# A change to a kernel

A Trainium2 kernel in raw Bass. Each change is traced through the code before it is run; then its result is given, and at the end why.

## The inputs

From the reference program:

~~~python
D_MODEL = 1024
BATCH = 1
SEQ = 256
DEPTH = 2
GRID_W = 64
CTX_LEN = 256
D_SSM = 512
SSM_GROUP = 16
N_SSM_GROUPS = D_SSM // SSM_GROUP
SSM_STATE = 64
D_CONV = 512
CONV_WIDTH = 31
CONV_PAD = CONV_WIDTH // 2
D_MIX = D_SSM + D_CONV
D_IN = D_SSM + 2 * D_CONV
D_FF = 2816
N_EXPERTS = 8
TOP_K = 2
D_FF_EXPERT = 2816
N_MOD = 6
EPS = 1e-6
DT_MIN = 1e-3
DT_MAX = 1e-1
kernel_name = "hybrid_s5_conformer_moe_dit"
~~~

The reference program's inputs, by name, type and shape:

~~~text
x: float32 [1, 256, 1024]
c: float32 [1, 1024]
ctx: float32 [1, 256, 1024]
c_ctx: float32 [1024]
w_ada: float32 [2, 1024, 6144]
b_ada: float32 [2, 6144]
g_pre_mix: float32 [2, 1024]
g_post_mix: float32 [2, 1024]
g_pre_ffn: float32 [2, 1024]
g_post_ffn: float32 [2, 1024]
w_in: float32 [2, 1024, 1536]
ssm_lam_re: float32 [2, 2, 32, 64]
ssm_lam_im: float32 [2, 2, 32, 64]
ssm_log_dt: float32 [2, 2, 32]
ssm_b_re: float32 [2, 2, 32, 64, 16]
ssm_b_im: float32 [2, 2, 32, 64, 16]
ssm_c_re: float32 [2, 2, 32, 16, 64]
ssm_c_im: float32 [2, 2, 32, 16, 64]
ssm_d: float32 [2, 512]
ssm_w_glu: float32 [2, 512, 512]
ssm_b_glu: float32 [2, 512]
conv_w: float32 [2, 31, 512]
conv_b: float32 [2, 512]
conv_ln_g: float32 [2, 512]
conv_ln_b: float32 [2, 512]
w_out: float32 [2, 1024, 1024]
ffn_w_gate: float32 [1, 1024, 2816]
ffn_w_up: float32 [1, 1024, 2816]
ffn_w_down: float32 [1, 2816, 1024]
moe_w_router: float32 [1, 1024, 8]
moe_b_router: float32 [1, 8]
moe_w_gate: float32 [1, 8, 1024, 2816]
moe_w_up: float32 [1, 8, 1024, 2816]
moe_w_down: float32 [1, 8, 2816, 1024]
~~~

## The kernel

This version passes the check below. Parts that the changes do not touch are left out, as marked.

~~~python
from contextlib import ExitStack
import concourse.bass as bass
from concourse import mybir
ALU = mybir.AluOpType
ACT = mybir.ActivationFunctionType
AX_X = mybir.AxisListType.X
F32 = mybir.dt.float32
I32 = mybir.dt.int32
U32 = mybir.dt.uint32
P = 128
HP = 64
TWO_PI = 6.283185307179586
# ... lines 13 to 18 left out
def hybrid_backbone(nc, x, c, ctx_in, c_ctx, w_ada, b_ada, g_pre_mix, g_post_mix, g_pre_ffn, g_post_ffn, w_in,
# ... lines 20 to 22 left out
    _, S, D = x.shape
    T = 2 * S
# ... lines 25 to 39 left out
    NE = router_w.shape[2]
# ... lines 41 to 45 left out
    with ExitStack() as stack:
        sems = {}
        def sem(name):
            if name not in sems:
                sems[name] = stack.enter_context(nc.semaphore(name))
            return sems[name]
        def sb(name, shape, dt=F32):
            return stack.enter_context(nc.sbuf_tensor(name, shape, dt))
        hT = sb("hT", [P, KC, T])
# ... lines 55 to 60 left out
        ps = stack.enter_context(nc.psum_tensor("ps", [P, 8, 512], F32))
# ... lines 62 to 93 left out
        NH = NE // 2
        NW = 1
        NM_ = NH - NW
        TP = P // 4
# ... lines 98 to 101 left out
        hs = view(5376, [2, D], "b f")
        hTs = view(7424, [2, 8, P], "b t s")
        last_u = view(7424, [4, 512], "q n")
        yH = view(9472, [D], "n")
        yL = view(10496, [512], "n")
        Gt = view(11008, [NE + NM_, S], "r t")
        htok = view(13824, [2, D], "i n")
        arow = view(15872, [D], "n")
# ... lines 110 to 116 left out
        ident = sb("ident", [P, P])
        ones = sb("ones", [P, P])
        before = sb("before", [P, P])
        eyeh = sb("eyeh", [P, GH])
        eps_t = sb("eps_t", [P, 1])
# ... lines 122 to 145 left out
        yB = sg[:, 0, :]
# ... lines 147 to 169 left out
        mine = sb("mine", [P, 2, 2])
        who = sb("who", [P, NE])
        who_i = sb("who_i", [P, NE], I32)
        who2_i = sb("who2_i", [P, NE], I32)
        far = sb("far", [P, 2])
# ... lines 175 to 181 stand in the diff
        root_tick = sb("root_tick", [P, 1])
        rowsT = spare[:, 3200:3712]
        eye2 = spare[:, 3712:3776]
        dgs = dg[:].rearrange("p a (b x) -> p (a b) x", b=2)
        def table(l, h, qq, d):
            if qq == 0:
                return Fq[:, d]
            if h and l:
                v = apad[:, :, 0, 0:S] if d == 0 else aT[:, MC:KC, 0:S]
# ... lines 191 to 200 left out
        assert sorted(ORDER) == list(range(CW))
        MT = MC - 1
        OWN_TAPS = [(16, 23), (10, 14)]
        def exchanged(l, m):
            return aT[:, MC + m, LAT if l else ALL].rearrange("p (i t) -> p i t", t=S)
# ... lines 206 to 225 left out
        NU = 2 * D
# ... lines 227 to 282 left out
            return LAT if n > 4 else ALL
        def streams(cs):
            return [(1, LAT)] if cs == LAT else [(0, slice(0, S)), (1, LAT)]
        flat_pad = apad[:].rearrange("p m i t -> p (m i t)")[:, 0:2 * D]
        ftok = flat_pad.rearrange("p (i n) -> p i n", i=2)
# ... lines 288 to 295 stand in the diff
            return items[i][0] < NW
        def width(i):
            return CHUNK[items[i][1]][1]
        def parts(i):
            return 2 if big(i) else 1
        def piece(i, j):
# ... lines 302 to 304 left out
            if j:
                return 2, w // 2, TP * (w // 256), 4
            return w // 256, 0, P, 0
        def hidden(i):
            w = width(i)
            if heavy(i):
                return [(slice(0, P), 0, 0, w)]
            if not big(i):
                return [(slice(0, P), 0, 0, w // 2)]
            if w == 1024:
                return [(slice(0, P), 0, 0, 768)]
            return [(slice(0, P), 0, 0, w // 2), (slice(0, TP * (w // 256)), 512, w // 2, 256)]
        NBUF = 12
        gate_end, down_end, up_end, turned = [], [], [], []
        n_blocks = n_parts = 0
        for i in range(NI):
            n_blocks += KC // 2
            gate_end.append(n_blocks)
            if i:
                n_blocks += width(i - 1) // 256
                down_end.append(n_blocks)
            n_blocks += KC // 2
            up_end.append(n_blocks)
            n_parts += parts(i)
            turned.append(n_parts)
        n_blocks += width(NI - 1) // 256
        down_end.append(n_blocks)
# ... lines 332 to 340 left out
        def result(q):
            return hT[:, 2 * q:2 * q + 2, 0:S]
        def quarter_of(v):
            return v.rearrange("p (k t) -> p k t", t=S)
# ... lines 345 to 364 left out
        def _(sp):
# ... lines 366 to 412 left out
            def experts(ph, by_rank):
                n, expert = ph * n_blocks, {}
                def load(n, i, src):
                    if n >= NBUF:
                        sp.wait_ge(sem("block_used"), n - NBUF + 1)
                    first = n - ph * n_blocks < NBUF
                    if first and n % NBUF == NBUF - 1:
                        sp.wait_ge(sem("gates_turned"), 5 * ph + 4)
# ... lines 421 to 451 left out
            for q in range(4):
                tt, g = divmod(q, 2)
                sp.wait_ge(sem("rows_out"), q + 1)
                sp.dma_start(out[0, tt * P:(tt + 1) * P, 512 * g:512 * g + 512], result(q)).then_inc(sem("out_done"), 16)
            sp.wait_ge(sem("out_done"), 64)
        @block.gpsimd
        def _(pool):
# ... lines 459 to 464 left out
            pool.memset(ident[:], 0.0).then_inc(n, 1)
            pool.memset(ones[:], 1.0).then_inc(n, 1)
            pool.memset(eps_t[:], EPS).then_inc(n, 1)
# ... lines 468 to 496 left out
        def _(act):
# ... lines 498 to 515 left out
            for k in range(KC):
                act.wait_ge(sem("x_turned"), k + 1)
                act.activation(hT[:, k, :], ps[:, 3 + k % 4, :], ACT.Copy).then_inc(sem("x_copied"), 1)
# ... lines 519 to 525 left out
            def copy_w(l, h, qq, banks):
                n = quarter(l, h, qq)
                for i in range(4):
                    act.wait_ge(sem("w_turned"), 4 * n + i + 1)
                    act.activation(Wst[:, i // 2, i % 2, 4 * qq:4 * qq + 4, :],
                                   ps[:, banks[i], :].rearrange("p (q x) -> p q x", q=4), ACT.Copy).then_inc(sem("w_copied"), 1)
            def spread_b(l, h, qq):
                for i in range(4):
                    d, r_ = i // 2, i % 2
                    b = Bb[:, r_, d, HQ * h + 4 * qq:HQ * h + 4 * qq + 4, :].rearrange("p q (s h) -> p q s h", s=1)
                    act.activation(table(l, h, qq, d)[:, r_].rearrange("p q (s h) -> p q s h", h=GH),
                                   b.broadcast_to([P, 4, CL, GH]), ACT.Copy).then_inc(sem("b_spread"), 1)
            def copy_u(l, i):
# ... lines 539 to 551 left out
                act.activation(dst[HP:P], src[:, 1], ACT.Copy).then_inc(sem(f"u_copied{l}"), 1)
# ... lines 553 to 559 left out
            def exchange(l, m):
                act.wait_ge(sem(f"gated{l}"), MC)
                for a in range(2):
                    to, fr = slice(HP * (1 - a), HP * (1 - a) + HP), slice(HP * a, HP * a + HP)
                    act.activation(exchanged(l, m)[to], apad[fr, m, l:2, PAD:PAD + S], ACT.Copy).then_inc(sem("exchanged"), 1)
# ... lines 565 to 580 left out
            def norm(n, src, ready):
                cs = norm_cols(n)
                for k in range(KC):
# ... lines 584 to 587 left out
                    act.activation(sq[:, i % 2, cs], src(k), ACT.Square, scale=D ** -0.5).then_inc(sem("sq_ready"), 1)
# ... lines 589 to 597 left out
            def root(n):
                cs = norm_cols(n)
                act.wait_ge(sem("sq_used"), KC * n + KC)
                act.activation(std[:, cs], ps[:, 6, cs], ACT.Sqrt, bias=eps_t[:, 0:1]).then_inc(sem("std_ready"), 1)
            def shift(n):
                l, i = n // 4, 3 * (n % 4 // 2)
                for k in range(KC):
                    for j, (s, cols_) in enumerate(streams(norm_cols(n))):
                        act.wait_ge(sem(f"scaled{n}"), k * len(streams(norm_cols(n))) + j + 1)
                        act.activation(aT[:, k, cols_], aT[:, k, cols_], ACT.Identity,
                                       bias=modT[:, l, KC * i + k, s:s + 1]).then_inc(sem(f"a_ready{n}"), 1)
            def conv_out(l, m):
                act.wait_ge(sem("tap_used"), (l * MT + m + 1) * CW)
                n = T - S * l
                act.activation(aT[:, MC + m, S * l:T], ps[:, 7, 0:n], ACT.Identity,
                               bias=vT[:, 72 + MC * l + m:73 + MC * l + m])
# ... lines 614 to 616 left out
            for l in range(L):
                lat = LAT if l else ALL
                n0 = 4 * l
                if l:
                    norm(n0, lambda k: hT[:, k, norm_cols(n0)], lambda k: act.wait_ge(sem("h_ready3"), k + 1))
                shift(n0)
                def copy_t1(i):
                    act.wait_ge(sem(f"u_done{l}"), i + 1)
                    act.activation(T1[:, :, i, :], ps[:, i, :].rearrange("p (g h) -> p g h", h=GH), ACT.Copy).then_inc(sem("t1_copied"), 1)
                def copy_x(h):
                    for i in range(4):
# ... lines 628 to 635 left out
                        act.activation(o, src, ACT.Copy).then_inc(sem("x_states"), 1)
                def copy_r(h, qq, banks):
                    n = 4 * l + 2 * h + qq
                    for i in range(4):
                        act.wait_ge(sem("r_done"), 4 * n + 2 * (i // 2) + 2)
                        act.activation(R_of[qq][:, i // 2, i % 2], ps[:, banks[i], :].rearrange("p (q x) -> p q x", q=4),
                                       ACT.Copy).then_inc(sem("r_copied"), 1)
# ... lines 643 to 719 left out
                for m in range(MC):
# ... lines 721 to 723 left out
                    act.activation(sq[:, m % 2, lat], aT[:, MC + m, lat], ACT.Square, scale=DS ** -0.5).then_inc(sem("ln_sq"), 1)
# ... lines 725 to 727 left out
                act.activation(std[:, lat], ps[:, 6, lat], ACT.Sqrt, bias=eps_t[:, 0:1]).then_inc(sem("ln_std"), 1)
                for m in range(MC):
                    act.wait_ge(sem("ln_scaled"), MC * l + m + 1)
                    act.activation(aT[:, MC + m, lat], aT[:, MC + m, lat], ACT.Silu,
                                   scale=vT[:, 80 + MC * l + m:81 + MC * l + m],
                                   bias=vT[:, 88 + MC * l + m:89 + MC * l + m]).then_inc(sem("cv_ready"), 1)
                for m in range(MC):
# ... lines 735 to 737 left out
                    act.activation(sg[:, m % 2, lat], ps[:, m, lat], ACT.Sigmoid,
                                   bias=vT[:, 64 + MC * l + m:65 + MC * l + m]).then_inc(sem("glu_sig"), 1)
                norm_projected(n0 + 1, lambda k: yE[:, k, lat])
                norm(n0 + 2, lambda k: hT[:, k, lat], lambda k: act.wait_ge(sem(f"h_ready{n0 + 1}"), k + 1))
                shift(n0 + 2)
                if l == 0:
                    for b in range(2 * FU):
                        if b >= 2:
                            act.wait_ge(sem("ffn_c"), 7 * b - 7)
                        for i, n in enumerate((1, 5)):
                            act.wait_ge(sem("ffn_p"), made(b, n))
                            act.activation(carried(b, i), product(n), ACT.Copy).then_inc(sem("ffn_t"), 1)
# ... lines 750 to 754 left out
            for i in range(4):
                act.wait_ge(sem("ftok_turned"), i + 1)
                act.activation(ftok[:, i // 2, 512 * (i % 2):512 * (i % 2) + 512], ps[:, i, :], ACT.Copy)\
# ... lines 758 to 760 left out
            for i in range(4):
                act.wait_ge(sem("htok_turned"), i + 1)
                act.activation(htok[:, i // 2, 512 * (i % 2):512 * (i % 2) + 512], ps[:, i, :], ACT.Copy)\
                    .then_inc(sem("htok_copied"), 1)
            act.wait_ge(sem("gain_rows"), 1)
            act.activation(arow.rearrange("p (b n) -> p b n", b=2), ps[:, 6:8, :], ACT.Copy).then_inc(sem("arow_copied"), 1)
            def experts(ph):
                b0, t0, i0, p0 = ph * n_blocks, ph * n_parts, ph * NI, ph * NH
                for k in range(KC):
                    act.wait_ge(sem("gathered"), KC * ph + k + 1)
                    b = 2 * (k % 4)
                    act.activation(xg[:, k, :], ps[:, b:b + 2, :].rearrange("p b n -> p (b n)")[:, 0:NSLOTS], ACT.Copy)\
                        .then_inc(sem("moved"), 1)
                for i in range(4):
                    act.wait_ge(sem("gates_turned"), 5 * ph + i + 1)
                    act.activation(Gt[:, 4 * (i // 2):4 * (i // 2) + 4, P * (i % 2):P * (i % 2) + P],
                                   ps[:, 4 + i, :].rearrange("p (r s) -> p r s", r=4), ACT.Copy).then_inc(sem("moved"), 1)
                act.wait_ge(sem("gates_turned"), 5 * ph + 5)
                act.activation(Gt[:, NE:NE + NM_, :].rearrange("p r (t s) -> p t r s", t=2),
                               ps[:, 4:6, 0:P * NM_].rearrange("p t (r s) -> p t r s", r=NM_), ACT.Copy).then_inc(sem("moved"), 1)
                def copy_turned(i):
                    for j in range(parts(i)):
                        act.wait_ge(sem("h_turned"), t0 + turned[i] - parts(i) + j + 1)
                        if i >= 2:
                            act.wait_ge(sem("block_used"), b0 + down_end[i - 2])
                        nt, _, rows, t = piece(i, j)
                        act.activation(hTs[:, i % 2, t:t + nt, 0:rows],
                                       ps[:, 4, 0:P * nt].rearrange("p (t s) -> p t s", t=nt)[:, :, 0:rows],
                                       ACT.Copy).then_inc(sem("h_copied"), 1)
# ... lines 790 to 796 stand in the diff
                        return
                    for q in range(2):
# ... lines 799 to 804 stand in the diff
                    if i:
                        copy_turned(i - 1)
                    act.wait_ge(sem("block_used"), b0 + gate_end[i])
                    for rows, at_, to, n in hidden(i):
                        last = act.activation(hs[rows, i % 2, to:to + n], ps[rows, 0:2, :].rearrange("p b n -> p (b n)")[:, at_:at_ + n],
                                              ACT.Silu)
# ... lines 811 to 836 stand in the diff
                return pe.matmul(o, lhs, rhs, start=start, stop=stop)
            def turn(o, i, n=P):
                return pe.transpose(o, i, ident[0:n, 0:n])
            def step_in(n):
# ... lines 841 to 998 left out
            for l in range(L):
# ... lines 1000 to 1086 left out
                def over_tiles(name, count, bank):
                    pe.wait_ge(sem(name), count)
                    mm(ps[:, bank, lat], ones[:], rstd[:, lat]).then_inc(sem("ln_sum"), 1)
# ... lines 1090 to 1189 left out
            for tt in range(2):
                mm(ps[:, 4 + tt, 0:NE], ones[0:1, :], br[:], True, False)
            for k in range(KC):
                pe.wait_ge(sem("a_ready6"), k + 1)
                for tt in range(2):
                    last = mm(ps[:, 4 + tt, 0:NE], aT[:, k, S + P * tt:S + P * tt + P], wr[:, k, :], False, k == KC - 1)
            last.then_inc(sem("logits"), 1)
            for i in range(4):
                for k in range(4):
                    last = turn(ps[:, i, P * k:P * k + P], aT[:, 4 * (i % 2) + k, S + P * (i // 2):S + P * (i // 2) + P])
# ... lines 1200 to 1206 left out
            for i in range(4):
                pe.wait_ge(sem("ftok_copied"), i + 1)
                for k in range(4):
                    last = turn(ps[:, i, P * k:P * k + P], hT[:, 4 * (i % 2) + k, S + P * (i // 2):S + P * (i // 2) + P])
                last.then_inc(sem("htok_turned"), 1)
            pe.wait_ge(sem("gain_diag"), KC)
            pe.wait_ge(sem("std_ready"), 7)
            for k in range(KC):
                last = mm(ps[:, 6 + k // 4, P * (k % 4):P * (k % 4) + P], ones[:], dgA[:, k, :])
            last.then_inc(sem("gain_rows"), 1)
            def experts(ph):
# ... lines 1218 to 1224 stand in the diff
                    elif ph == 0:
                        pe.wait_ge(*((sem("htok_copied"), 2), (sem("htok_copied"), 4), (sem("routed"), 1),
                                     (sem("arow_copied"), 1))[k])
                    b = 2 * (k % 4)
                    for lo, hi in ((0, 512), (512, NSLOTS)):
                        for tt in range(2):
                            if k == 0 and lo == 0:
                                pe.wait_ge(sem("selected"), 2 * ph + tt + 1)
                            last = mm(ps[:, b + lo // 512, 0:hi - lo], ftok[:, tt, P * k:P * k + P], Sel[:, tt, lo:hi], tt == 0, tt == 1)
                    last.then_inc(sem("gathered"), 1)
                def turn_gates():
                    pe.wait_ge(sem("gates_ready"), 2 * (ph + 1))
# ... lines 1237 to 1240 left out
                    pe.wait_ge(sem("moved"), MOVED * ph + KC + 2)
                    for i in range(2):
                        for j in range(NM_):
                            last = turn(ps[:, 4 + i, P * j:P * j + P], SgB[:, i, j, :])
                    last.then_inc(sem("gates_turned"), 1)
                def turn_h(i, j):
                    pe.wait_ge(sem("h_ready"), i0 + i + 1)
# ... lines 1248 to 1254 stand in the diff
                    last.then_inc(sem("h_turned"), 1)
                def project_in(n, i, bank, between):
                    r, w = items[i][0], width(i)
                    def last_slots(n, d):
                        lhs = [xg[:, 2 * d + j, SLOT0[r] + HP:SLOT0[r + 1]] for j in range(2)]
                        for j in range(2):
                            for g in range(w // 256):
                                last = mm(ps[TP * g:TP * g + TP, bank + 1, 0:256], lhs[j],
                                          wblock(n)[:, j, 256 * g:256 * g + 256], d + j == 0, 2 * d + j == KC - 1)
                        last.then_inc(sem("block_used"), 1)
                    for d in range(KC // 2):
                        pe.wait_ge(sem(f"block_in{n % NBUF}"), 16 * (n // NBUF + 1))
                        if i == 0 and bank == 0:
                            pe.wait_ge(sem("moved"), MOVED * ph + max(5, 2 * d + 2))
                        b = wblock(n)
                        for j in range(2):
                            k = 2 * d + j
                            if heavy(i):
                                lhs = xg[:, k, P * r:P * r + P]
                                mm(ps[:, bank, :], lhs, b[:, j, 0:512], k == 0, k == KC - 1)
                                last = mm(ps[:, bank + 1, 0:w - 512], lhs, b[:, j, 512:w], k == 0, k == KC - 1)
                            elif big(i):
                                for g in range(2):
                                    for t in range(2):
                                        mm(ps[HP * g + TP * t:HP * g + TP * t + TP, bank, 0:w // 2],
                                           xg[:, k, SLOT0[r] + TP * t:SLOT0[r] + TP * t + TP],
                                           b[:, j, w // 2 * g:w // 2 * g + w // 2], k == 0, k == KC - 1)
                            else:
                                lhs = xg[:, k, SLOT0[r]:SLOT0[r] + HP]
                                for g in range(2):
                                    last = mm(ps[HP * g:HP * g + HP, bank, 0:w // 2], lhs,
                                              b[:, j, w // 2 * g:w // 2 * g + w // 2], k == 0, k == KC - 1)
                        if heavy(i) or not big(i):
                            last.then_inc(sem("block_used"), 1)
# ... lines 1289 to 1293 left out
                def project_out(n, i):
                    (r, c), w = items[i], width(i)
                    pe.wait_ge(sem("h_copied"), t0 + turned[i])
                    if c == 0 and p0 + i // 6:
                        for g in range(2):
                            pe.wait_ge(sem(f"y_ready{g}"), 2 * (p0 + i // 6))
                    tiles, blocks = w // P, w // 256
                    def last_slots(n, d):
                        for t in (2 * d, 2 * d + 1):
                            for g in range(4):
                                last = mm(ps[TP * g:TP * g + TP, 6, 0:256], hTs[:, i % 2, 4 + t % 2, TP * (t // 2):TP * (t // 2) + TP],
                                          wblock(n)[:, t % 2, 256 * g:256 * g + 256], c == 0 and t == 0, c == NC - 1 and t == tiles - 1)
                        last.then_inc(sem("block_used"), 1)
                    for d in range(blocks):
                        pe.wait_ge(sem(f"block_in{n % NBUF}"), 16 * (n // NBUF + 1))
                        b = wblock(n)
                        for j in range(2):
                            t = 2 * d + j
                            first, end = c == 0 and t == 0, c == NC - 1 and t == tiles - 1
                            h, u = divmod(t, blocks)
                            for g in range(2):
                                if heavy(i):
                                    last = mm(ps[:, 5 + g, :], hTs[:, i % 2, t, :], b[:, j, 512 * g:512 * g + 512], first, end)
                                elif big(i):
                                    for e in range(0, HP, TP):
                                        mm(ps[HP * g + e:HP * g + e + TP, 5, :], hTs[:, i % 2, u, HP * h + e:HP * h + e + TP],
                                           b[:, j, 512 * g:512 * g + 512], first, end)
                                else:
                                    at_ = HP * (1 - g if r >= NH + NW else g)
                                    last = mm(ps[at_:at_ + HP, 7, :], hTs[:, i % 2, u, HP * h:HP * h + HP],
                                              b[:, j, 512 * g:512 * g + 512], first, end)
                        if heavy(i) or not big(i):
                            last.then_inc(sem("block_used"), 1)
                        else:
# ... lines 1328 to 1340 stand in the diff
                        mm(o, Gt[:, r, tok], yH[:, 512 * g:512 * g + 512], True, False)
                        mm(o, Gt[half, NH + r, tok], yL[half, :], False, True).then_inc(sem("spread"), 1)
# ... lines 1343 to 1348 stand in the diff
                    def turn_last(d):
                        if i and (d == 0 if big(i - 1) else d == 1):
                            turn_h(i - 1, 0)
# ... lines 1352 to 1361 stand in the diff
                    if i == 0:
                        turn_gates()
                    if i:
                        n = project_out(n, i - 1)
                    if i0 + i:
                        pe.wait_ge(sem("h_ready"), i0 + i)
                    n = project_in(n, i, 2, spread_last)
# ... lines 1369 to 1375 stand in the diff
            with pe.If(over > 0):
                experts(1)
            pe.nop()
        @block.vector
        def _(dve):
# ... lines 1381 to 1394 left out
            link(dve.tensor_reduce(eyeh[:], ident[:].rearrange("p (s h) -> p h s", h=GH), AX_X, ALU.add))
# ... lines 1396 to 1410 left out
            for l in range(L):
                for b, k in ((1, 0), (2, 1)):
                    src = ps[:, b, 256 * (b - 1):256 * (b - 1) + MC * L * CW].rearrange("p (m k) -> p m k", m=MC)
                    taken = slice(l * CW + k, (l + 1) * CW, 2)
# ... lines 1415 to 1417 left out
            tt_(eye2, ident[:, 0:HP], ident[:, HP:P], ALU.add).then_inc(sem("par"), 1)
# ... lines 1419 to 1430 left out
            for k in range(KC):
# ... lines 1432 to 1434 left out
                stt(sq[:, k % 2, :], hT[:, k, :], 1.0 / D, hT[:, k, :], ALU.mult, ALU.mult).then_inc(sem("sq_ready"), 1)
# ... lines 1436 to 1548 left out
            def out_table(l, h):
# ... lines 1550 to 1554 left out
                for b in range(2):
# ... lines 1556 to 1569 left out
                    ts_(tick[:], eps_t[:], 0.0, None, ALU.mult).then_inc(sem("out_table"), 1)
            def in_table(l, h, qq):
# ... lines 1572 to 1590 left out
                ts_(tick[:], eps_t[:], 0.0, None, ALU.mult).then_inc(sem("f_ready"), 1)
# ... lines 1592 to 1607 left out
            def scale(n):
# ... lines 1609 to 1614 left out
            def add_back(n, y):
                norm(n)
                ss = streams(norm_cols(n))
                for k in range(KC):
# ... lines 1619 to 1621 left out
                    if k:
                        dve.wait_ge(sem(f"y_scaled{n}"), len(ss) * k)
                        cs = norm_cols(n)
                        tt_(hT[:, k - 1, cs], hT[:, k - 1, cs], y(k - 1, cs), ALU.add).then_inc(sem(f"h_ready{n}"), 1)
                dve.wait_ge(sem(f"y_scaled{n}"), len(ss) * KC)
                cs = norm_cols(n)
                tt_(hT[:, KC - 1, cs], hT[:, KC - 1, cs], y(KC - 1, cs), ALU.add).then_inc(sem(f"h_ready{n}"), 1)
            def copy_y(n, y, between=None):
                cs = norm_cols(n)
                for m in range(KC):
                    dve.wait_ge(sem(f"y_done{n}"), m + 1)
                    if m == KC - 1:
                        dve.wait_ge(sem("sq_ready"), KC * n + KC)
                    dve.tensor_copy(y(m, cs), ps[:, m % 4, cs]).then_inc(sem(f"y_copied{n}"), 1)
                    if m == 1:
                        dve.wait_ge(sem("sq_ready"), KC * n + 2)
                        tt_(rstd[:, cs], sq[:, 0, cs], sq[:, 1, cs], ALU.add).then_inc(sem("sq_used"), 2)
                    elif 1 < m < KC - 1:
                        dve.wait_ge(sem("sq_ready"), KC * n + m + 1)
                        dve.wait_ge(sem("sq_used"), KC * n + m)
                        tt_(rstd[:, cs], rstd[:, cs], sq[:, m % 2, cs], ALU.add).then_inc(sem("sq_used"), 1)
                    if between:
                        between(m)
            def recur(l, h, within=None, after=None):
# ... lines 1646 to 1700 left out
                for d in range(2):
# ... lines 1702 to 1706 left out
                    for r in range(2):
                        need(made - 2 + 2 * r)
                        o = entering[:, d, r].rearrange("p q (i b) -> p q i b", b=nb)
                        summed = mark(tt_(o, prods[2 * r], prods[2 * r + 1], ALU.subtract if r == 0 else ALU.add))
# ... lines 1711 to 1718 left out
                ts_(tick[:], eps_t[:], 0.0, None, ALU.mult).then_inc(sem("p_ready"), 1)
            for l in range(L):
# ... lines 1721 to 1727 left out
                def gate(m):
# ... lines 1729 to 1731 left out
                    tt_(o, v.rearrange("p (i t) -> p i t", t=S), o, ALU.mult).then_inc(sem(f"gated{l}"), 1)
# ... lines 1733 to 1759 left out
                def over_tiles(m, done, first=None):
                    need(done)
                    other = rstd[:, lat] if first is None else aT[:, MC + first, lat]
# ... lines 1763 to 1899 left out
            dve.memset(yB, 0.0).then_inc(sem("spread_zeroed"), 1)
            dve.memset(hT[:, :, 0:S], 0.0).then_inc(sem("spread_zeroed"), 1)
# ... lines 1902 to 1932 left out
            dve.tensor_copy(who_i[:], who[:]).then_inc(sem("ranked"), 1)
# ... lines 1934 to 1942 left out
            def select(ph):
# ... lines 1944 to 1957 left out
                for i in range(2):
                    link(ts_(pick, iota_s, mine[:, i, 0:1], None, ALU.is_equal))
                    stt(Sel[:, i, :], iota_s, mine[:, i, 1:2], pick, ALU.is_equal, ALU.add).then_inc(sem("selected"), 1)
                    dve.wait_ge(sem("selected"), 2 * ph + i + 1)
            def gates(ph):
                light = iota_s[:, SLOT0[NH]:].rearrange("p (r d s) -> p r d s", r=NH, d=1)
                mid = iota_s[:, SLOT0[NW]:SLOT0[NH]].rearrange("p (r s) -> p r s", r=NM_)
                mid_b = mid[:, :, HP:].rearrange("p r (d s) -> p r d s", d=1).broadcast_to([P, NM_, 4, TP])
                for i in range(2):
                    for j, o, b in ((0, Sg[:, i], SgB[:, i]), (1, Sg1, SgB1)):
                        w = gw[:, i, 3 - j:4 - j]
                        halves = o.rearrange("p r (d s) -> p r d s", d=2)
                        for to, slots in ((o[:, 0:NW].rearrange("p r s -> p (r s)"), iota_s[:, 0:SLOT0[NW]]),
                                          (halves[:, NH:NH + NW], light[:, 0:NW].broadcast_to([P, NW, 2, HP])),
                                          (halves[:, NW:NH, 0], mid[:, :, 0:HP]),
                                          (halves[:, NH + NW:NE, 1], mid[:, :, 0:HP]),
                                          (halves[:, NW:NH, 1], light[:, NW:NH, 0]),
                                          (halves[:, NH + NW:NE, 0], light[:, NW:NH, 0]),
                                          (b.rearrange("p r (d s) -> p r d s", d=4), mid_b)):
                            ts_(to, slots, mine[:, i, j:j + 1], w, ALU.is_equal, ALU.mult).then_inc(sem("gate_part"), 1)
                    dve.wait_ge(sem("gate_part"), 28 * ph + 14 * i + 14)
                    tt_(Sg[:, i], Sg[:, i], Sg1, ALU.add)
                    tt_(SgB[:, i], SgB[:, i], SgB1, ALU.add).then_inc(sem("gates_ready"), 1)
                    dve.wait_ge(sem("gates_ready"), 2 * ph + i + 1)
# ... lines 1982 to 1994 left out
            link(tt_(far[:, 1:2], who[:, 1:2], who[:, NH:NH + 1], ALU.subtract))
            link(stt(who[:, NH:NH + 1], far[:, 1:2], far[:, 0:1], who[:, NH:NH + 1], ALU.mult, ALU.add))
            dve.tensor_copy(who2_i[:], who[:]).then_inc(sem("routed"), 1)
            def experts(ph):
                b0, i0, p0 = ph * n_blocks, ph * NI, ph * NH
# ... lines 2000 to 2006 stand in the diff
                        return
                    dve.tensor_copy(yH[HP:P, 0:512], ps[HP:P, 7, :]).then_inc(sem("y_ready0"), 1)
                    for q in range(2, 4):
# ... lines 2010 to 2052 stand in the diff
                dve.reciprocal(rrms[:, tt:tt + 1], rms[:, tt:tt + 1]).then_inc(sem("rrms_ready"), 1)
            def finish(q):
                tt, g = divmod(q, 2)
                dve.wait_ge(sem("y_scaled7"), q + 1)
# ... lines 2057 to 2072 stand in the diff
        "ffn_w_down", "moe_w_router", "moe_b_router", "moe_w_gate", "moe_w_up", "moe_w_down"]
_OUTS = [((1, 256, 1024), "float32")]
def kernel(**inputs):
    import numpy as _np
    import concourse.bacc as _bacc
# ... lines 2078 to 2092 left out
~~~

## The check

Each version is built for the chip and then run in the instruction-level simulator with its race detector on. The run must end, and the outputs must be finite and agree with the reference within bounds. A version can fail by a data race, a semaphore race, a deadlock, NaN or inf, wrong values, a read of memory that it has not written, or a refusal by the build. The simulator fills memory that was never written with NaN and refuses most reads of bytes that still belong to an earlier tile.

## Change 1, to the kernel above

~~~diff
--- before.py
+++ after.py
@@ -175,7 +175,6 @@
         most = sb("most", [P, 1])
         most_i = sb("most_i", [P, 1], I32)
         ssq = sb("ssq", [P, 4])
-        ssq_e = sb("ssq_e", [P, 2])
         rms = sb("rms", [P, 2])
         rrms = sb("rrms", [P, 2])
         tick = sb("tick", [P, 1])
@@ -288,8 +287,14 @@
         CHUNK = [(0, 1024), (1024, 1024), (2048, 768)]
         NC = len(CHUNK)
         PAIRS = [1, 0, *range(2, NH)]
-        items = [(r, c) for p in PAIRS for c in range(NC) for r in (p, NH + p)]
+        LAST = PAIRS[-1]
+        items = [(r, c) for p in PAIRS[:-1] for c in range(NC) for r in (p, NH + p)]
+        items += [(r, c) for r in (LAST, NH + LAST) for c in range(NC)]
         NI = len(items)
+        ALONE = NI - NC
+        SPREADS = 4 * NH + 4
+        END = (5, 6, 0, 1)
+        assert LAST >= NW
         def big(i):
             return items[i][0] < NH
         def heavy(i):
@@ -790,7 +795,7 @@
                 def copy_y(p):
                     act.wait_ge(sem("block_used"), b0 + down_end[6 * p + 5])
                     if p0 + p:
-                        act.wait_ge(sem("spread"), 4 * (p0 + p))
+                        act.wait_ge(sem("spread"), SPREADS * ph + 4 * p)
                     if PAIRS[p] < NW:
                         for g in range(2):
                             act.activation(yH[:, 512 * g:512 * g + 512], ps[:, 5 + g, :], ACT.Copy).then_inc(sem(f"y_ready{g}"), 1)
@@ -799,6 +804,15 @@
                         act.activation(yB[TP * q:TP * q + TP, 256 * (q % 2):256 * (q % 2) + 256],
                                        ps[TP * q:TP * q + TP, 6, 0:256], ACT.Copy)
                     for g in range(2):
+                        act.activation(yH[HP * g:HP * g + HP, 512 * g:512 * g + 512], ps[HP * g:HP * g + HP, 5, :], ACT.Copy)\
+                            .then_inc(sem(f"y_ready{g}"), 1)
+                def copy_alone():
+                    act.wait_ge(sem("block_used"), b0 + down_end[ALONE - 1])
+                    act.wait_ge(sem("spread"), SPREADS * ph + 4 * (NH - 1))
+                    for g in range(2):
+                        for q in (2 * g, 2 * g + 1):
+                            act.activation(yB[TP * q:TP * q + TP, 256 * (q % 2):256 * (q % 2) + 256],
+                                           ps[TP * q:TP * q + TP, 6, 0:256], ACT.Copy)
                         act.activation(yH[HP * g:HP * g + HP, 512 * g:512 * g + 512], ps[HP * g:HP * g + HP, 5, :], ACT.Copy)\
                             .then_inc(sem(f"y_ready{g}"), 1)
                 for i in range(NI):
@@ -811,26 +825,25 @@
                     last.then_inc(sem("silu_done"), 1)
                     if i and i % 6 == 0:
                         copy_y(i // 6 - 1)
+                    if i == ALONE:
+                        copy_alone()
                 copy_turned(NI - 1)
-                copy_y(NH - 1)
+                act.activation(root_tick[:], eps_t[:], ACT.Sqrt)
+                act.wait_ge(sem("spread"), SPREADS * ph + 4 * NH)
+                act.wait_ge(sem("block_used"), b0 + n_blocks)
+                act.activation(yH[0:HP, 512:D], ps[0:HP, 7, :], ACT.Copy).then_inc(sem("y_ready1"), 1)
             experts(0)
             act.wait_ge(sem("routed"), 1)
             over = act.value_load(most_i[0:1, 0:1], min_val=0, max_val=S)
             with act.If(over > 0):
                 experts(1)
-            act.activation(who[:, 0:1], eps_t[:], ACT.Sqrt)
+                act.wait_ge(sem("spread"), 2 * SPREADS)
             for tt in range(2):
-                a, b = 2 * tt, 2 * tt + 1
-                act.wait_ge(sem("summed"), a + 1)
-                act.activation(quarter_of(hs[:, tt, 0:512]), result(a), ACT.Square,
-                               scale=D ** -0.5, accum_out=ssq[:, a:a + 1]).then_inc(sem("squared"), 1)
-                act.wait_ge(sem("squared"), 3 * tt + 1)
-                act.activation(ssq_e[:, tt:tt + 1], ssq[:, a:a + 1], ACT.Identity, bias=eps_t[:, 0:1]).then_inc(sem("squared"), 1)
-                act.wait_ge(sem("summed"), b + 1)
-                act.activation(quarter_of(hs[:, tt, 512:D]), result(b), ACT.Square,
-                               scale=D ** -0.5, accum_out=ssq[:, b:b + 1]).then_inc(sem("squared"), 1)
-                act.wait_ge(sem("squared"), 3 * tt + 3)
-                act.activation(rms[:, tt:tt + 1], ssq[:, b:b + 1], ACT.Sqrt, bias=ssq_e[:, tt:tt + 1]).then_inc(sem("rms_ready"), 1)
+                act.wait_ge(sem("spread"), SPREADS - 2 + 2 * tt)
+                act.activation(hs[:, tt, :].rearrange("p (b n) -> p b n", b=2), ps[:, END[2 * tt]:END[2 * tt] + 2, :], ACT.Square,
+                               scale=D ** -0.5, accum_out=ssq[:, tt:tt + 1]).then_inc(sem("squared"), 1)
+                act.wait_ge(sem("squared"), tt + 1)
+                act.activation(rms[:, tt:tt + 1], ssq[:, tt:tt + 1], ACT.Sqrt, bias=eps_t[:, 0:1]).then_inc(sem("rms_ready"), 1)
         @block.tensor
         def _(pe):
             def mm(o, lhs, rhs, start=True, stop=True):
@@ -1218,7 +1231,7 @@
                 b0, t0, i0, p0 = ph * n_blocks, ph * n_parts, ph * NI, ph * NH
                 n = b0
                 if ph:
-                    pe.wait_ge(sem("spread_added"), 4 * NH)
+                    pe.wait_ge(sem("spread_added"), SPREADS)
                 for k in range(KC):
                     if k >= 4:
                         pe.wait_ge(sem("moved"), MOVED * ph + k - 3)
@@ -1248,7 +1261,7 @@
                     if t0 + turned[i] - parts(i) + j:
                         pe.wait_ge(sem("h_copied"), t0 + turned[i] - parts(i) + j)
                     if i >= 6:
-                        pe.wait_ge(sem("spread_added"), 4 * (p0 + i // 6))
+                        pe.wait_ge(sem("spread_added"), SPREADS * ph + (4 * NH if i >= ALONE else 4 * (i // 6)))
                     nt, c0, rows, _ = piece(i, j)
                     for t in range(nt):
                         last = turn(ps[:, 4, P * t:P * t + rows], hs[0:rows, i % 2, c0 + P * t:c0 + P * t + P], rows)
@@ -1328,13 +1341,13 @@
                             last_slots(n, d)
                         n += 1
                     return n
-                def spread(p, q, bank):
+                def spread(p, q):
                     tt, g = q // 2, q % 2
                     if q < 2:
                         pe.wait_ge(sem(f"y_ready{q}"), 2 * (p0 + p + 1))
-                    if bank == 4 and q:
-                        pe.wait_ge(sem("spread_added"), 4 * (p0 + p) + q)
-                    o = ps[:, bank, :]
+                    if q:
+                        pe.wait_ge(sem("spread_added"), SPREADS * ph + 4 * p + q)
+                    o = ps[:, 4, :]
                     tok, half = slice(P * tt, P * tt + P), slice(HP * g, HP * g + HP)
                     r = PAIRS[p]
                     if r < NW:
@@ -1343,6 +1356,28 @@
                         return
                     mm(o, Gt[:, NH * g + r, tok], yH[:, 512 * g:512 * g + 512], True, False)
                     mm(o, Gt[half, NE + r - NW, tok], yB[half, :], False, True).then_inc(sem("spread"), 1)
+                def spread_alone(q):
+                    tt, g = q // 2, q % 2
+                    if q < 2:
+                        pe.wait_ge(sem(f"y_ready{g}"), 2 * (p0 + NH) - 1)
+                    if q:
+                        pe.wait_ge(sem("spread_added"), SPREADS * ph + 4 * (NH - 1) + q)
+                    tok, half = slice(P * tt, P * tt + P), slice(HP * g, HP * g + HP)
+                    mm(ps[:, 4, :], Gt[half, NH * g + LAST, tok], yH[half, 512 * g:512 * g + 512], True, False)
+                    mm(ps[:, 4, :], Gt[half, NE + LAST - NW, tok], yB[half, :], False, True).then_inc(sem("spread"), 1)
+                def carry(q):
+                    if q == 0:
+                        pe.wait_ge(sem("spread_added"), SPREADS * ph + 4 * NH)
+                    if q == 2:
+                        pe.wait_ge(sem("silu_done"), i0 + NI)
+                    mm(quarter_of(ps[:, END[q], :]), ident[:], result(q), True, False)
+                def spread_end(q):
+                    tt, g = q // 2, q % 2
+                    if q < 2:
+                        pe.wait_ge(sem(f"y_ready{g}"), 2 * (p0 + NH))
+                    tok, other = slice(P * tt, P * tt + P), slice(HP * (1 - g), HP * (1 - g) + HP)
+                    mm(ps[:, END[q], :], Gt[other, NH * g + LAST, tok], yH[other, 512 * g:512 * g + 512], False, True)\
+                        .then_inc(sem("spread"), 1)
                 for i in range(NI):
                     if i0 + i:
                         pe.wait_ge(sem("silu_done"), i0 + i)
@@ -1352,10 +1387,14 @@
                         if i and big(i - 1) and d == 1:
                             turn_h(i - 1, 1)
                     def spread_last(d):
-                        if i and i % 6 == 0:
+                        if i == ALONE or i and i % 6 == 0:
                             if d == 0:
                                 pe.wait_ge(sem("h_copied"), t0 + turned[i - 1])
-                            spread(i // 6 - 1, d, 4)
+                            spread_alone(d) if i == ALONE else spread(i // 6 - 1, d)
+                        if i == ALONE + 1 and d < 2:
+                            carry(d)
+                        if i == NI - 1 and d >= 2:
+                            carry(d)
                     if i == 1:
                         pe.wait_ge(sem("moved"), MOVED * (ph + 1))
                     n = project_in(n, i, 0, turn_last)
@@ -1369,7 +1408,7 @@
                 turn_h(NI - 1, 0)
                 project_out(n, NI - 1)
                 for q in range(4):
-                    spread(NH - 1, q, q)
+                    spread_end(q)
             experts(0)
             pe.wait_ge(sem("routed"), 1)
             over = pe.value_load(most_i[0:1, 0:1], min_val=0, max_val=S)
@@ -2000,7 +2039,7 @@
                 def copy_y(p):
                     dve.wait_ge(sem("block_used"), b0 + down_end[6 * p + 5])
                     if p0 + p:
-                        dve.wait_ge(sem("spread"), 4 * (p0 + p))
+                        dve.wait_ge(sem("spread"), SPREADS * ph + 4 * p)
                     if PAIRS[p] < NW:
                         for g in range(2):
                             dve.tensor_copy(yL[HP * g:HP * g + HP, :], ps[HP * g:HP * g + HP, 7, :]).then_inc(sem(f"y_ready{g}"), 1)
@@ -2010,43 +2049,44 @@
                         dve.tensor_copy(yB[TP * q:TP * q + TP, 256 * (q % 2):256 * (q % 2) + 256],
                                         ps[TP * q:TP * q + TP, 6, 0:256])
                     dve.tensor_copy(yH[0:HP, 512:D], ps[0:HP, 7, :]).then_inc(sem("y_ready1"), 1)
-                def add(p, q, bank):
-                    dve.wait_ge(sem("spread"), 4 * (p0 + p) + q + 1)
-                    k = 4 * (q // 2) + 2 * (q % 2)
-                    o = hT[:, k:k + 2, 0:S]
-                    tt_(o, o, ps[:, bank, :].rearrange("p (k t) -> p k t", t=S), ALU.add).then_inc(sem("spread_added"), 1)
+                def add(p, q):
+                    dve.wait_ge(sem("spread"), SPREADS * ph + 4 * p + q + 1)
+                    tt_(result(q), result(q), quarter_of(ps[:, 4, :]), ALU.add).then_inc(sem("spread_added"), 1)
                 for i in range(NI):
-                    if i and i % 6 == 0:
-                        copy_y(i // 6 - 1)
+                    ended = NH - 1 if i == ALONE else i // 6 - 1 if i % 6 == 0 else -1
+                    if ended >= 0:
+                        if i < ALONE:
+                            copy_y(ended)
                         for q in range(3):
-                            add(i // 6 - 1, q, 4)
+                            add(ended, q)
                     dve.wait_ge(sem("silu_done"), i0 + i + 1)
                     dve.wait_ge(sem("block_used"), b0 + up_end[i])
                     for rows, at_, to, n in hidden(i):
                         o = hs[rows, i % 2, to:to + n]
                         last = tt_(o, o, ps[rows, 2:4, :].rearrange("p b n -> p (b n)")[:, at_:at_ + n], ALU.mult)
                     last.then_inc(sem("h_ready"), 1)
-                    if i and i % 6 == 0:
-                        add(i // 6 - 1, 3, 4)
-                copy_y(NH - 1)
-            def last_sum(q):
-                return tt_(result(q), result(q), quarter_of(ps[:, q, :]), ALU.add)
+                    if ended >= 0:
+                        add(ended, 3)
+                dve.wait_ge(sem("block_used"), b0 + n_blocks)
+                dve.tensor_copy(yH[HP:P, 0:512], ps[HP:P, 7, :]).then_inc(sem("y_ready0"), 1)
+            def end_sum(q):
+                return quarter_of(ps[:, END[q], :])
             dve.wait_ge(sem("spread_zeroed"), 2)
             dve.wait_ge(sem("routed"), 1)
             over = dve.value_load(most_i[0:1, 0:1], min_val=0, max_val=S)
             experts(0)
             with dve.If(over > 0):
                 for q in range(4):
-                    dve.wait_ge(sem("spread"), 4 * (NH - 1) + q + 1)
-                    last_sum(q).then_inc(sem("spread_added"), 1)
-                dve.wait_ge(sem("spread_added"), 4 * NH)
+                    dve.wait_ge(sem("spread"), 4 * NH + q + 1)
+                    dve.tensor_copy(result(q), end_sum(q)).then_inc(sem("spread_added"), 1)
+                dve.wait_ge(sem("spread_added"), SPREADS)
                 select(1)
                 gates(1)
                 experts(1)
-                dve.wait_ge(sem("spread"), 8 * NH)
+                dve.wait_ge(sem("spread"), 2 * SPREADS)
             def gained(q):
-                dve.wait_ge(sem("summed"), q + 1)
-                tt_(quarter_of(last_u[:, q, :]), result(q), quarter_of(arow[:, 512 * (q % 2):512 * (q % 2) + 512]), ALU.mult)\
+                dve.wait_ge(sem("spread"), 4 * NH + q + 1)
+                tt_(quarter_of(last_u[:, q, :]), end_sum(q), quarter_of(arow[:, 512 * (q % 2):512 * (q % 2) + 512]), ALU.mult)\
                     .then_inc(sem("y_scaled7"), 1)
             def root(tt):
                 dve.wait_ge(sem("rms_ready"), tt + 1)
@@ -2057,16 +2097,15 @@
                 dve.wait_ge(sem("rrms_ready"), tt + 1)
                 stt(result(q), quarter_of(last_u[:, q, :]), rrms[:, tt:tt + 1], quarter_of(htok[:, tt, 512 * g:512 * g + 512]),
                     ALU.mult, ALU.add).then_inc(sem("rows_out"), 1)
-            for q in range(4):
-                dve.wait_ge(sem("spread"), 4 * (NH - 1) + q + 1)
-                last_sum(q).then_inc(sem("summed"), 1)
-                if q == 3:
-                    root(0)
+            for q in range(3):
                 gained(q)
+            root(0)
             finish(0)
+            finish(1)
+            gained(3)
             root(1)
-            for q in range(1, 4):
-                finish(q)
+            finish(2)
+            finish(3)
 _INS = ["x", "c", "ctx", "c_ctx", "w_ada", "b_ada", "g_pre_mix", "g_post_mix", "g_pre_ffn", "g_post_ffn", "w_in",
         "ssm_lam_re", "ssm_lam_im", "ssm_log_dt", "ssm_b_re", "ssm_b_im", "ssm_c_re", "ssm_c_im", "ssm_d",
         "ssm_w_glu", "ssm_b_glu", "conv_w", "conv_b", "conv_ln_g", "conv_ln_b", "w_out", "ffn_w_gate", "ffn_w_up",
~~~

### Trace

1. Hunks in order.
- `ssq_e` (SBUF, 2 columns) goes.
- `items` is reordered for the last pair; `ALONE`, `SPREADS`, `END` are new.
- ACT `copy_y` gets a new `spread` count. `copy_alone` is new (banks 5, 6 to yH, yB; `y_ready0/1`).
- ACT tail: one bank 7 half to yH, a Sqrt into `root_tick`, then Square straight from PSUM banks 5:7 and 0:2 into hs and ssq.
- PE: the phase wait and `turn_h` wait change; `spread` always uses bank 4; `spread_alone`, `carry`, `spread_end` are new.
- DVE: `copy_y`, `add` and the loop change; the If copies PSUM to hT; `gained` reads PSUM; the final order changes.

2. Constants. NE = 8, so NH = 4, NW = 1, NM_ = 3, PAIRS = [1,0,2,3], LAST = 3. Items 0..17 are three interleaved pairs, 18..20 are (3,0..2), 21..23 are (7,0..2). NI = 24, ALONE = 21, SPREADS = 20. `spread` per phase: 12 from pairs 0..2 (iterations 6, 12, 18), 4 from `spread_alone`, 4 from `spread_end`, 20 in all. `spread_added`: 12 + 4 = 16, and 4 more only inside the If. The phase 1 wait for 20 is met there.

3. Do consecutive big items (18, 19, 20) break the double buffers? `gate_end`, `down_end`, `turned` are rebuilt from `items`. `copy_turned(i)` waits `down_end[i - 2]` before refilling hTs[i%2]. Gate banks 0 and 1 wait `silu_done` for item i-1; up banks wait `h_ready`. Banks 5 and 6 accumulate over c = 0..2 with `first` at c == 0 only. `turn_last` turns part 0 at d = 0 and part 1 at d = 1, and part 1 waits `h_copied`, which ACT raises at the start of iteration i, before its gate wait. That closes. The deferral lines after `project_in`'s block loop and SP's load loop are left out.

4. Bank 4 sharing. `turn_h(20)` in iteration 21 needs `spread_added` 12, reached in iteration 18. `spread_alone(0)` waits `h_copied` for item 20. `turn_h(21)` in iteration 22 needs 16: `add(3,0..2)` come before item 21's multiply and `add(3,3)` after it. No cycle appears, since `spread_alone(3)` runs in iteration 21 at d = 3 and its wait is for 15.

5. `y_ready`. Each of pairs 0..2 gives 2 per semaphore, so 6. `copy_alone` makes 7 each; DVE's tail makes `y_ready0` 8, ACT's makes `y_ready1` 8. `spread_alone` waits `2 * (p0 + NH) - 1` = 7, `spread_end` 8. Could DVE's tail increment supply the 7? It waits `block_used` at `b0 + n_blocks`, which PE reaches only after `spread_alone`. Not possible. Item 21 has c == 0 and waits 6, already met. Phase 1 adds 8.

6. Reading of the halves. `halves[:, NW:NH, 0]` holds mid slots and `halves[:, NW:NH, 1]` light ones; for rows NH+ the sides swap. `spread_alone` with g = 0 uses rows 0:64 and yH[0:64, 0:512], filled from bank 5; `spread_end` with g = 0 uses rows 64:128, filled from ps[64:128, 7], where `at_ = HP * (1 - g)` put it. Both yB halves enter once, in `spread_alone`. The sum is complete.

7. Hazards on yH and yB. `copy_alone` waits `spread` 12, so `spread(2,3)` has finished reading. ACT's tail waits 16. DVE's tail has passed 16 through `add(3,3)`. The tail bank 7 reads are of different quadrants (ACT 0:64, DVE 64:128) and PE is then in `spread_end` on other banks.

8. `carry`. In iteration 22, `carry(0)` waits `spread_added` 16: hT is final, and `spread_alone` has seen both ACT copies of banks 5 and 6. In iteration 23 at d = 2, `silu_done` 24 frees bank 0; bank 1 was last written for item 20 and read by its Silu. ACT needs only item 23's gate, already issued, and `turn_h(22)`. Items 21..23 write banks 0, 2, 4, 7 only, so no `start` clears banks 5, 6 or 1, and nothing gates into bank 0 afterwards. Identity times `result(q)` with start True, then one accumulating matmul, gives the sum. hT rows 0:S were zeroed before, so no NaN enters.

9. The If. DVE waits 17..20 and copies to `result(q)`, bringing `spread_added` to 20; PE's phase 1 gather into all banks waits for that. Phase 1 counts become 32, 36, 40. ACT and DVE both wait 40 inside, so the later waits for 17..20 cannot pass early with phase 0 sums. Without overflow they read phase 0's end sums directly.

10. Final buffers. `last_u` overlaps hTs (both at 7424); hTs readers precede `spread` 17 on PE, whose matmuls complete in order by the Trainium skill's TensorE page. hs is rewritten by Square after `spread` 18, past every transpose. `finish(q)` writes hT, last read by `carry`. `gained(0..2)`, `root(0)`, `finish(0)`, `finish(1)`, `gained(3)`, `root(1)`: `y_scaled7` is 3 before `finish(0)`, 4 before `finish(2)`. `rms` needs only `spread` and `squared`. `rows_out` comes in q order for SP. `gained` has one PSUM input, which is legal. ssq is written before `squared` releases the Sqrt; no printed line still uses `ssq_e` or `summed`.

11. Bank use at the end. ACT's Square reads banks 5 and 6 after `spread` 18; DVE's `gained(0)` reads bank 5 after 17 and `gained(1)` bank 6 after 18. What orders ACT and DVE here? No printed wait does: `y_scaled7` goes to DVE and `squared` to ACT. The same holds for bank 0 (`gained(2)`) and bank 1 (`gained(3)`), though `gained(3)` comes after `root(0)`. The Trainium skill's PSUM page says two engines on one bank and quadrant collide, reads against reads included, on the chip. The stated check is a simulator with a race detector, and two reads carry no data dependence; no byte changes. Writes against reads on these banks are all ordered: PE finishes banks 5 and 6 before 18 and bank 1 before 20. This remains the one open risk, for B.

12. Weighing. Counts, banks and halves close in both the plain and overflow cases. The riskiest new access is the paired PSUM read by ACT and DVE in step 11; its data is closed by `act.wait_ge(sem("spread"), SPREADS - 2 + 2 * tt)`, but its bank sharing is closed by no line. The forecast is a pass, with a bank conflict report as the main alternative.

Verdict before the run: it passes the check (chance of passing: 66 in 100).

### Result

The version failed with a data race.

~~~text
PsumBankConflict: PSUM bank conflict (core 0): Activation READ(ps) and the earlier DVE READ(ps) both use PSUM bank 5, partitions 0-31, and nothing orders them: the earlier instruction is DVE instruction #1491 and engine Activation is only synchronized with DVE instructions through #1490.
Prior Instruction I-17532 : DVE TensorTensor wait:S[spread]>=17 out=[dt.float32@work_set+7424:[[18944, 128], [1, 512]]] in=[dt.float32@ps_set+2560:[[4096, 128], [1, 512]], dt.float32@work_set+15872:[[18944, 128], [1, 512]]] op=AluOpType.mult  update:S[y_scaled7]++1
Current Instruction I-4862 : ACT Activation wait:S[spread]>=18 out=[dt.float32@work_set+5376:[[18944, 128], [1, 1024]], dt.float32@ssq_set:[[4, 128], [1, 1]]] in=[dt.float32@ps_set+2560:[[4096, 128], [1, 1024]], 0, 0.03125, 0] func=ActivationFunctionType.Square  update:S[squared]++1
~~~

## Trying a fix

Step 11 found this fault: `gained(0)`, DVE #1491 released by `spread` 17, and ACT's tt = 0 Square, released by 18, both read bank 5. Each shared bank needs a cross-engine wait: `y_scaled7` 2 then 3 before the Squares, `squared` 2 before `gained(3)`.

~~~diff
--- before.py
+++ after.py
@@ -841,4 +841,5 @@
             for tt in range(2):
                 act.wait_ge(sem("spread"), SPREADS - 2 + 2 * tt)
+                act.wait_ge(sem("y_scaled7"), 2 + tt)
                 act.activation(hs[:, tt, :].rearrange("p (b n) -> p b n", b=2), ps[:, END[2 * tt]:END[2 * tt] + 2, :], ACT.Square,
                                scale=D ** -0.5, accum_out=ssq[:, tt:tt + 1]).then_inc(sem("squared"), 1)
@@ -2103,4 +2104,5 @@
             finish(0)
             finish(1)
+            dve.wait_ge(sem("squared"), 2)
             gained(3)
             root(1)
~~~

Banks 5, 6 and 0 are now read by DVE first, bank 1 by ACT first. The first three `gained` calls need nothing from ACT's tail, and both Squares precede `gained(3)`, so no cycle forms. Later `y_scaled7` increments follow the counted ones on DVE. The main risk is a second fault, perhaps in the overflow path or a left-out line, that the early stop hid. A pass is likely. Chance of passing: 85 in 100.

The patched version passed the check.

The run confirms that the two added wait lines, with the banks taken in a fixed order, clear the report; the patched version was not run on a chip. Neither hunk was tested alone. The patch cures the fault, giving up the overlap of each Square with the `gained` calls on its own banks. The first Square, on banks 5 and 6, may still run beside `gained(2)`, on bank 0. The forecast's "need nothing from ACT's tail" is false: `gained(1)` and `gained(2)` need its bank 7 copy, through `y_ready1`; that copy precedes the new waits.

## Why change 1 failed

The deciding rule is the Trainium skill's PSUM page: two engines must not use one bank × quadrant at once, two reads included. Before the change, ACT's Squares read hT in SBUF, and only `last_sum` on DVE read the end banks. A chip would be harmed if the reads overlap (not run): the page measured such reads raising `PSUM_COLLISION`, mostly with wrong data. One `spread_end` matmul and its `y_ready1` wait separate the two releases.

The trace in hindsight. Step 11 went wrong, and step 12 after it. Step 11 found the unordered pair and cited the rule, then set it aside because "two reads carry no data dependence; no byte changes". That assumed, unchecked, that the check looks only for data dependence. The page it cited treats read against read as a collision, so the pair was a reason to forecast a failure.

Its aside that `gained(3)` comes after `root(0)` protects nothing: `rms_ready` at 1 orders only ACT's first Square, whereas bank 1 is read by the second. Bank 1 therefore needs an order of its own, which the patched version gives by the wait on `squared`. Step 10 tested the PSUM read in `gained` only for operand legality ("one PSUM input"). The counts in steps 2, 5 and 9 hold.

To carry over. When a change makes two engines read a result straight from PSUM instead of from an SBUF copy, look for an order between the two readers of each bank × quadrant, through one wait or a chain of them. A shared wait on the producing matmul does not order them. Any two accesses by different engines count, read against read and different columns included.
